# A change to a kernel

A Trainium2 kernel in raw Bass. Each change is traced through the code before it is run; then its result is given, and at the end why.

## The inputs

From the reference program:

~~~python
D_MODEL = 1024
BATCH = 1
SEQ = 256
DEPTH = 2
GRID_W = 64
CTX_LEN = 256
HEAD_DIM = 64
ATTN_WIDTH = D_MODEL // 2
N_Q_HEADS = ATTN_WIDTH // HEAD_DIM
N_KV_HEADS = N_Q_HEADS // 4
GQA_GROUP = N_Q_HEADS // N_KV_HEADS
KV_WIDTH = N_KV_HEADS * HEAD_DIM
POOL_WINDOWS = (2, 4, 8, 16)
N_POOL_GROUPS = len(POOL_WINDOWS)
POOL_WIDTH = D_MODEL // 4
POOL_GROUP = POOL_WIDTH // N_POOL_GROUPS
N_FOURIER_GROUPS = 4
FOURIER_WIDTH = D_MODEL // 4
FOURIER_GROUP = FOURIER_WIDTH // N_FOURIER_GROUPS
MIX_WIDTH = ATTN_WIDTH + POOL_WIDTH + FOURIER_WIDTH
Q_END = ATTN_WIDTH
K_END = Q_END + KV_WIDTH
KV_END = K_END + KV_WIDTH
POOL_END = KV_END + POOL_WIDTH
IN_WIDTH = POOL_END + FOURIER_WIDTH
D_FF = -(-8 * D_MODEL // (3 * 256)) * 256
Q_BLOCK = 128
ROPE_THETA = 10000.0
EPS = 1e-6
DEPTH_2 = 1
D_MIX = D_MODEL
D_ATT = D_MIX // 2
ATT_HEAD_DIM = 64
ATT_HEADS = D_ATT // ATT_HEAD_DIM
D_MLSTM = D_MIX - D_ATT
MLSTM_HEADS = 4
MLSTM_HEAD_DIM = D_MLSTM // MLSTM_HEADS
def setup_inputs(seed=0):
    out = dict(first_inputs(seed))
    for name, value in second_inputs(seed + 1).items():
        if name != "x":
            out[name + "_2"] = value
    return out
def setup_inputs(seed=0):
    import zlib
    import numpy as np
    out = dict(_drawn_inputs(seed))
    spreads = {}
    factors = {'b_ada': 2.732,
     'g_mix': 4.772,
     'g_ffn': 2.847,
     'q_gain': 8.0,
     'k_gain': 8.0,
     'pool_scale': 6.508,
     'b_ada_2': 3.596,
     'norm1_g_2': 8.0,
     'conv_b_2': 64.0,
     'attn_out_g_2': 8.0,
     'mlstm_out_g_2': 8.0,
     'norm2_g_2': 8.0,
     'b_rg_2': 8.0,
     'b_re_2': 34.337,
     'norm_f_g_2': 8.755}
    for name, (base, spread) in spreads.items():
        noise = np.random.default_rng([zlib.crc32(name.encode()), seed]).standard_normal(out[name].shape)
        drawn = base * np.exp(spread * noise) if base else spread * noise
        out[name] = jnp.asarray(drawn.astype(out[name].dtype))
    for name, factor in factors.items():
        out[name] = (out[name] * factor).astype(out[name].dtype)
    return out
~~~

## The kernel

This version passes the check below. Parts that the changes do not touch are left out, as marked.

~~~python
import numpy as np
import concourse.bass as bass
from concourse import mybir
F32 = mybir.dt.float32
F32R = mybir.dt.float32r
BF16 = mybir.dt.bfloat16
I32 = mybir.dt.int32
U32 = mybir.dt.uint32
ALU = mybir.AluOpType
ACT = mybir.ActivationFunctionType
AX = mybir.AxisListType
D = 1024
KT = 8
NEG = -1.0e30
EPS = 1e-6
HALF = 11
N_EXP = 32
CAP = 32
N_EXTRA = 15
BATCH = 8
N_BLOCKS = N_EXP + N_EXTRA
# ... lines 22 to 96 left out
KB = 1024
BASE = 16512
SLOTS = 8
# ... lines 100 to 102 left out
        self.slot, self.landed, self.fill, self.used, self.after = slot, landed, fill, None, None
# ... lines 104 to 115 left out
        load.after, self.inside[k] = self.inside[k], load
# ... lines 117 to 120 left out
        self.parts, self.n, self.N, self.out, self.pair, self.bank, self.after = parts, n, N, None, pair, None, None
def fm(ap, k):
    return ap.rearrange("p (k n) -> p k n", k=k)
def block_program(nc, A):
    def sem(name):
        return nc.alloc_semaphore(name)
    def at(name, shape, dt, off):
        return nc.alloc_sbuf_tensor_at(name, shape, dt, offset=BASE + off)
    oX, oH, oG, oR, oZ, oS, oW = 0, 16 * KB, 48 * KB, 92 * KB, 156 * KB, 176 * KB, 176 * KB + 9888
    o2 = oG + 16 * KB
    XT = at("XT", [128, KT, 512], F32, oX)
    HH = at("HH", [128, KT, 512], F32R, oH)
    HL = at("HL", [128, KT, 512], F32R, oH + 16 * KB)
# ... lines 134 to 143 left out
    ONES = at("ONES", [128, 128], F32, oS + 3072)
    VEC = at("VEC", [128, 304], F32, oS + 3584)
# ... lines 146 to 149 left out
    EB = at("EB", [128, 8], F32, oS + 8832)
# ... lines 151 to 159 left out
    MT = [at(f"MT{i}", [128, 512], F32, oH + 12 * KB + 2 * KB * i) for i in range(3)]
    MU = [at(f"MU{i}", [128, 512], F32, oG + 38 * KB + 2 * KB * i) for i in range(3)]
    P1 = [at(f"P{i}", [128, 512], F32, o) for i, o in enumerate(
        (oH + 18 * KB, oH + 20 * KB, oH + 22 * KB, oH + 8 * KB, oH + 10 * KB))]
    PT = [at(f"PT{i}", [128, 4, 256], F32, oH + 24 * KB + 4 * KB * i) for i in range(2)]
# ... lines 165 to 183 left out
    PT2 = [at(f"PTB{j}", [128, 2, 256], F32, oG + (8 + 2 * j) * KB) for j in range(2)]
    RSA = at("RSA", [128, 256], F32, oG + 7 * KB)
    SQ = [at(f"SQ{j}", [128, 512], F32, oG + (12 + 2 * j) * KB) for j in range(2)]
    WT = at("WT", [128, 4, 256], F32, oZ)
    SWt = at("SWt", [128, 4, 256], F32, oZ + 4 * KB)
    QW = at("QW", [128, 4, 128], F32, oZ + 8 * KB)
    KW = at("KW", [128, 4, 128], F32, oZ + 10 * KB)
    CN = at("CN", [128, 4, 129], F32, oG + 4 * KB)
    HN = at("HN", [128, 4, 2, 128], F32, oG + 12 * KB)
    DN = at("DN", [128, 4, 256], F32, o2)
    JK = XT[:, 0, 256:512]
    AO = [XT[:, 1 + p, 256:512] for p in range(4)]
    H2 = at("H2", [128, 8, 256], F32, o2)
    WR = at("WR", [128, 8, 36], F32, oZ + 16 * KB)
    RB = at("RB", [128, 36], F32, oZ + 16 * KB + 1152)
    RT = at("RT", [128, 1700], F32, oZ)
    INTS = at("INTS", [128, 32], I32, oZ + 6912)
    WS4 = at("WS4", [128, N_BLOCKS], F32, oZ + 7168)
    PW = at("PW", [128, 4, 128], F32, oZ + 8 * KB)
    QW2 = at("QW2", [128, 4, N_BLOCKS], F32, oZ + 10 * KB)
    DG = at("DG", [128, 4, 128], F32, oZ + 11 * KB)
    GSR = at("GSR", [128, 2, 256], F32, oZ + 14 * KB)
    H2T = at("H2T", [128, 2, 1024], F32, oG)
    G8T = at("G8T", [8, 128], F32, oG + 8 * KB)
    G2Q = at("G2Q", [128, 256], F32, oG + 9 * KB)
    NFB = at("NFB", [128, 1024], F32, oG + 10 * KB)
    XG = [at(f"XG{i}", [128, 8, 256], F32, oH + 8 * KB * i) for i in range(2)]
    SLOT = [at(f"SLOT{i}", [128, 2, 256], F32, oH + 16 * KB + 2 * KB * i) for i in range(2)]
    SB_T = [at(f"SBT{i}", [128, 256], F32, oH + 20 * KB + KB * i) for i in range(3)]
    U = [at(f"U{i}", [128, 256], F32, oH + 23 * KB + KB * i) for i in range(2)]
    SIL = at("SIL", [128, 4, 32], F32, oH + 25 * KB)
    HT = [at(f"HT{i}", [128, 4, 32], F32, oH + 26 * KB + 512 * i) for i in range(2)]
    Y = [at(f"Y{i}", [128, 256], F32, oH + 27 * KB + KB * i) for i in range(2)]
# ... lines 217 to 223 stand in the diff
    bd = RES[:, S_BD:S_COS]
    cos1, sin1 = RES[:, S_COS:S_SIN], RES[:, S_SIN:S_END]
    rb = TMP[7]
    V2 = 2
    d_ring = [sem(f"d_ring{k}") for k in range(SLOTS)]
    d_res, d_vec, d_wp, d_two, d_wr, d_out = (sem(n) for n in ("d_res", "d_vec", "d_wp", "d_two", "d_wr", "d_out"))
    s_init, s_vt, s_xt, s_x0, s_sc = (sem(n) for n in ("s_init", "s_vt", "s_xt", "s_x0", "s_sc"))
    s_amm, s_at, s_atr, s_mod = (sem(n) for n in ("s_amm", "s_at", "s_atr", "s_mod"))
    s_sqa, s_sqd, s_sum, s_ln, s_rstd, s_sg, s_t, s_affa, s_affp, s_hh, s_hl = (
        sem(n) for n in ("s_sqa", "s_sqd", "s_sum", "s_ln", "s_rstd", "s_sg", "s_t", "s_affa", "s_affp", "s_hh", "s_hl"))
    s_wh, s_wl, s_mm, s_xr = (sem(n) for n in ("s_wh", "s_wl", "s_mm", "s_xr"))
    s_evi, s_ztr, s_z = (sem(n) for n in ("s_evi", "s_ztr", "s_z"))
    s_hsq, s_hnm, s_hln, s_hex, s_hnd, s_rp, s_rope = (
        sem(n) for n in ("s_hsq", "s_hnm", "s_hln", "s_hex", "s_hnd", "s_rp", "s_rope"))
    s_sco, s_max, s_ex, s_rcp, s_nrm, s_tn, s_pt, s_pv = (
        sem(n) for n in ("s_sco", "s_max", "s_ex", "s_rcp", "s_nrm", "s_tn", "s_pt", "s_pv"))
    s_ot, s_gh, s_gl, s_mx, s_dm = (sem(n) for n in ("s_ot", "s_gh", "s_gl", "s_mx", "s_dm"))
    s_silu, s_gu, s_fh, s_fl = (sem(n) for n in ("s_silu", "s_gu", "s_fh", "s_fl"))
    s_tab, s_cs, s_cv, s_cvs, s_gt, s_ao, s_m2h, s_m2l, s_mla, s_mld, s_mlp = (
        sem(n) for n in ("s_tab", "s_cs", "s_cv", "s_cvs", "s_gt", "s_ao", "s_m2h", "s_m2l", "s_mla", "s_mld", "s_mlp"))
    s_rtp, s_rta, s_rtd, s_zero, s_close, s_g2, s_rs, d_nf = (
        sem(n) for n in ("s_rtp", "s_rta", "s_rtd", "s_zero", "s_close", "s_g2", "s_rs", "d_nf"))
# ... lines 246 to 252 stand in the diff
                                                  A[name][0].rearrange("(a p) d -> p a d", p=128)).then_inc(d_ring[k], 16))
    def column_load(src, c0, n):
        v = src.rearrange("(k p) n -> p k n", p=128)
        return ring.plan(lambda e, k: e.dma_start(fm(R[k][:, 0:8 * n], 8), v[:, :, c0:c0 + n]).then_inc(d_ring[k], 16))
    def down_load(src, k0, kn, c0):
        v = src.rearrange("(k p) n -> p k n", p=128)
        return ring.plan(lambda e, k: e.dma_start(fm(R[k][:, 0:kn * 256], kn), v[:, k0:k0 + kn, c0:c0 + 256])
                         .then_inc(d_ring[k], 16))
    def pair_rows(src):
        return [src[256 * g:256 * g + 256].rearrange("(k p) n -> p k n", p=64) for g in range(2)]
    def out_load(src, c0):
        lo, hi = pair_rows(src)
        rest = src[512:1024].rearrange("(k p) n -> p k n", p=128)
        def fill(e, k):
            dst = fm(R[k][:, :], 8)
            e.dma_start(dst[0:64, 0:4, :], lo[:, :, c0:c0 + 256]).then_inc(d_ring[k], 16)
            e.dma_start(dst[64:128, 0:4, :], hi[:, :, c0:c0 + 256]).then_inc(d_ring[k], 16)
            e.dma_start(dst[:, 4:8, :], rest[:, :, c0:c0 + 256]).then_inc(d_ring[k], 16)
        return ring.plan(fill, parts=3)
    def const_load(name, n):
        return ring.plan(lambda e, k: e.dma_start(R[k][:, 0:n], A[name]).then_inc(d_ring[k], 16), hold=True)
    tiles, ada = [], []
    ada_src = [A["w_ada"][0], A["w_ada"][1], A["w_ada_2"][0]]
    def ada_load(src):
        return ring.plan(lambda e, k: e.dma_start(R[k][:, :], src).then_inc(d_ring[k], 16))
    def plan_ada(n):
        for a in range(len(ada), len(ada) + n):
            c, k = 2048 * (a // 8 % 3), a % 8
            load = ada_load(ada_src[a // 24][128 * k:128 * k + 128, c:c + 2048])
            load.used = (s_amm, a + 1)
            ada.append(load)
    def plan_tiles(src, cols, N, fill=0, each=8):
        for j, c in enumerate(cols):
# ... lines 286 to 307 left out
    for i in range(2):
        N = 512 if i == 0 else 256
        first_of["in", i] = len(tiles)
        more = 2 if i == 0 else 0
# ... lines 312 to 315 left out
        plan_ada(more)
        consts.append((const_load("k_pool", 2048), const_load("k_mix", K_END)))
        plan_ada(more)
        plan_tiles(A["w_in"][i], [768, 896], N)
        plan_ada(2 * more)
        plan_tiles(A["w_in"][i], [1024, 1152], N)
        plan_ada(2 * more)
# ... lines 323 to 405 left out
        tile.after = last_in.get(tile.bank)
# ... lines 407 to 430 left out
    def dve_start(e):
        e.memset(ONES[:, :], 1.0).then_inc(s_init, 1)
        e.memset(WPF[:, :, :], 0.0).then_inc(s_init, 1)
        e.memset(EB[:, :], EPS).then_inc(s_init, 1)
# ... lines 435 to 484 left out
    def act_ada(e, b):
# ... lines 486 to 492 left out
        e.activation(AT[:, :], PS[6][:, :], ACT.Copy).then_inc(s_at, 1)
# ... lines 494 to 503 left out
    def dve_ada(e, b):
        which, c = b // 3, 16 * (b % 3)
        col = (V_BADA + 48 * which if which < 2 else V_BADA2) + c
        mod = MOD[:, which, c:c + 16, :].rearrange("p (g j) r -> p g j r", g=4)
        bias = VEC[:, col:col + 16].rearrange("p (g j) -> p g j", g=4).unsqueeze(3).to_broadcast([128, 4, 4, 3])
        e.wait_ge(s_atr, b + 1)
        e.tensor_tensor(mod, PS[7][:, :].rearrange("p (j g r) -> p g j r", j=4, g=4)[:, :, :, 0:3], bias, ALU.add).then_inc(s_mod, 1)
# ... lines 511 to 533 left out
    def pe_sum(e, n, k, N):
        e.wait_ge(s_sqd if k % 2 else s_sqa, 4 * n + k // 2 + 1)
        e.matmul(PS[5][:, 0:N], ONES[:, :], TMP[k % 4][:, 0:N], start=(k == 0), stop=(k == KT - 1)).then_inc(s_sum, 1)
    def act_warm(e, w):
        if w:
            e.wait_ge(s_warm, w)
        e.activation(EB[:, 1:2], ONES[:, 0:1], ACT.Ln).then_inc(s_warm, 1)
    def act_rstd(e, n, N, w):
        act_warm(e, w)
        e.wait_ge(s_sum, 8 * n + 8)
        e.activation(rb[:, 0:N], PS[5][:, 0:N], ACT.Ln, bias=EB[:, 0:1], scale=1.0 / D).then_inc(s_ln, 1)
        e.wait_ge(s_ln, n + 1)
        e.activation(rb[:, 0:N], rb[:, 0:N], ACT.Exp, scale=-0.5).then_inc(s_rstd, 1)
    def act_norm(e, n, N, pooled, cols, shift, dst=None):
        e.wait_ge(s_sg, n + 1)
        for k in range(KT):
# ... lines 550 to 552 left out
            e.activation(to[:, 0:cols], t[:, 0:cols], ACT.Identity, bias=shift(k), scale=SG[:, k, 0:1]).then_inc(s_affa, 1)
            if dst is None:
# ... lines 555 to 557 left out
                e.activation(HH[:, k, 0:N], t[:, 0:N], ACT.Copy).then_inc(s_hh, 1)
# ... lines 559 to 564 left out
    def dve_norm(e, n, N, scale, split=True, t0=None):
        scale(e)
# ... lines 567 to 591 left out
    def both_scales(n, i, j, v):
        return scale_of(n, SG[:, :, :], VEC[:, v:v + 8].unsqueeze(2).to_broadcast([128, 8, 2]), MOD[:, i, j:j + 8, 0:2],
# ... lines 594 to 606 left out
    OUT2_ROOMS = [held("WQ", fourth)] + [[at(f"WO{j}{x}", [128, 8, 128], F32R, oH + 8 * KB * j + 4 * KB * y)
# ... lines 608 to 650 left out
    def act_split(e, t):
# ... lines 652 to 656 left out
        for load, col, K in tiles[t].parts:
            e.wait_ge(d_ring[load.slot], load.landed)
            w, H = views(t, k0, load, col, K, room[t][0])
            last = e.activation(H, w, ACT.Copy)
# ... lines 661 to 720 left out
    def pe_linear(e, t0, n, xh, xl, ready, after=None, mid=None):
# ... lines 722 to 730 left out
    def linear(split, e, t0, n, after=None, begun=0, then=None):
# ... lines 732 to 749 left out
    def act_linear(e, t0, n, after=None, begun=0, then=None):
        linear(act_split, e, t0, n, after, begun, then)
    def dve_linear(e, t0, n, after=None, begun=0, then=None):
# ... lines 753 to 757 left out
    def dve_residual(e, t, key, i, j, gate, streams):
        e.wait_ge(s_mm, t + 1)
        for s in range(streams):
            sl = slice(256 * s, 256 * s + 256)
            col = V2 if i == 2 else s
            e.scalar_tensor_tensor(XT[:, j, sl], bank_of(t)[:, sl], MOD[:, i, gate + j, col:col + 1], XT[:, j, sl],
# ... lines 764 to 772 left out
    def act_in(e, i, j):
# ... lines 774 to 785 left out
        e.activation(dst, bank_of(t)[:, 0:N], ACT.Copy).then_inc(s_evi, 1)
# ... lines 787 to 816 left out
    def act_head_root(e, i, queries):
# ... lines 818 to 821 left out
        e.activation(root, sums, ACT.Ln, bias=EB[0:128 if queries else 32, 0:1], scale=1.0 / 64).then_inc(s_kq, 1)
        e.wait_ge(s_kq, c + 1)
        e.activation(root, root, ACT.Exp, scale=-0.5).then_inc(s_kq, 1)
    def dve_head_pick(e, i):
        e.wait_ge(s_mm, first_of["in", i] + 4)
        for h in range(2):
            e.tensor_reduce(HPR[:, h:h + 1], ident[:, 16 * h:128:32], AX.X, ALU.add).then_inc(s_hpk, 1)
        e.wait_ge(s_hpk, 4 * i + 2)
        for h in range(2):
            e.tensor_scalar(HPK[:, 64 * h:64 * h + 64], ONES[:, 0:64], HPR[:, h:h + 1], None, ALU.mult).then_inc(s_hpk, 1)
    def pe_head_spread(e, i, p):
# ... lines 833 to 843 left out
        for x in range(2):
            r = slice(64 * p - 64 + 32 * x, 64 * p - 32 + 32 * x)
# ... lines 846 to 944 left out
    A_LAYER, A_STREAM, A_KEYS = (0, 0, 1), (0, 1, 0), (4, 2, 4)
# ... lines 946 to 949 left out
    def pe_scores(e, A, s):
        i, st, m, a, n = A_LAYER[A], A_STREAM[A], s // 2, s % 2, 128 * A_KEYS[A]
        if a == 0 and st == 0:
# ... lines 953 to 958 left out
        for g in range(2):
            r = slice(64 * g, 64 * g + 64)
            q = QT[r, m, 256 * st + 128 * a:256 * st + 128 * a + 128]
            e.matmul(PS[g][:, 0:n], q, KTr[r, 256 * st:256 * st + n], start=True, stop=True).then_inc(s_sco, 1)
    def dve_max(e, A, s, g):
        v = 16 * A + 2 * s + g
        e.wait_ge(s_sco, v + 1)
        e.tensor_reduce(stats(v)[:, 0:1], PS[g][:, 0:128 * A_KEYS[A]], AX.X, ALU.max, negate=True).then_inc(s_max, 1)
    def act_exp(e, A, s, g):
# ... lines 968 to 971 left out
        e.activation(P1[v % 4][:, 0:n], PS[g][:, 0:n], ACT.Exp, bias=stats(v)[:, 0:1], accum_out=stats(v)[:, 1:2]).then_inc(s_ex, 1)
    def dve_divide(e, A, s, g):
        v, n = 16 * A + 2 * s + g, 128 * A_KEYS[A]
        st, P = stats(v), P1[v % 4]
        e.wait_ge(s_ex, v + 1)
        e.reciprocal(st[:, 2:3], st[:, 1:2]).then_inc(s_rcp, 1)
        e.wait_ge(s_rcp, v + 1)
        e.tensor_scalar(P[:, 0:n], P[:, 0:n], st[:, 2:3], None, ALU.mult).then_inc(s_nrm, 1)
# ... lines 980 to 990 left out
    def act_turned(e, A, s, g):
# ... lines 992 to 995 left out
        e.activation(PT[g][:, 0:nk, 128 * a:128 * a + 128], PS[2 + g][:, 0:128 * nk].rearrange("p (j n) -> p j n", n=128),
                     ACT.Copy).then_inc(s_pt, 1)
    def out_index(A, m):
        return (0, 4, 16)[A] + m
    def pe_values(e, A, m):
        i, st, nk = A_LAYER[A], A_STREAM[A], A_KEYS[A]
# ... lines 1002 to 1008 left out
        for j in range(nk):
            for g in range(2):
                mm = e.matmul(bank[64 * g:64 * g + 64, 0:256], Z[:, 2 * st + j, 64 * g:64 * g + 64], PT[g][:, j, :], start=(j == 0),
# ... lines 1012 to 1021 left out
        A, s = steps[x - 2]
# ... lines 1023 to 1070 left out
    def pe_scores2(e, s):
# ... lines 1072 to 1076 left out
        for j in range(a + 1):
            for g in range(2):
                r = slice(64 * g, 64 * g + 64)
# ... lines 1080 to 1083 left out
    def dve_max2(e, s):
        n = step2(s)[2]
        for g in range(2):
            v = 48 + 2 * s + g
            e.wait_ge(s_sco, v + 1)
            e.tensor_reduce(stats(v)[:, 0:1], PS[4 + g][:, 0:n], AX.X, ALU.max, negate=True).then_inc(s_max, 1)
    def act_exp2(e, s):
        n = step2(s)[2]
        for g in range(2):
# ... lines 1093 to 1096 left out
            e.activation(P2[v % 4][:, 0:n], PS[4 + g][:, 0:n], ACT.Exp, bias=stats(v)[:, 0:1], accum_out=stats(v)[:, 1:2])\
                .then_inc(s_ex, 1)
    def dve_divide2(e, s):
        n = step2(s)[2]
        for g in range(2):
            v = 48 + 2 * s + g
            e.wait_ge(s_ex, v + 1)
            e.reciprocal(stats(v)[:, 2:3], stats(v)[:, 1:2]).then_inc(s_rcp, 1)
# ... lines 1105 to 1117 left out
    def act_turned2(e, s):
# ... lines 1119 to 1122 left out
        for g in range(2):
            e.activation(PT2[g][:, 0:a + 1, 128 * a:128 * a + 128], PS[6][:, 256 * g:256 * g + n].rearrange("p (j n) -> p j n", n=128),
                         ACT.Copy).then_inc(s_pt, 1)
# ... lines 1126 to 1138 left out
    def act_out2(e, m):
        e.wait_ge(s_pv, 24 + 2 * m + 2)
        e.activation(AO[m], PS[7][:, 0:256], ACT.Copy).then_inc(s_ao, 1)
# ... lines 1142 to 1153 left out
    def pe_spread_a(e):
# ... lines 1155 to 1157 left out
        for m in range(4):
            r = slice(32 * m, 32 * m + 32)
# ... lines 1160 to 1164 left out
    def dve_out_copy(e, o, bank, scale=None):
# ... lines 1166 to 1168 left out
        if scale is None:
            e.tensor_copy(t[:, 0:256], bank[:, 0:256]).then_inc(s_ot, 1)
        else:
            e.tensor_scalar(t[:, 0:256], bank[:, 0:256], scale, None, ALU.mult).then_inc(s_ot, 1)
# ... lines 1173 to 1175 left out
    def dve_out(e, o, bank, m, lo, scale=None):
        dve_out_copy(e, o, bank, scale)
        dve_out_low(e, o, m, lo)
    def act_out(e, o, m, lo):
        e.wait_ge(s_ot, o + 1)
        e.activation(GH[:, m, lo:lo + 256], MU[o % 3][:, 0:256], ACT.Copy).then_inc(s_gh, 1)
# ... lines 1182 to 1201 left out
        for o, (S, x) in enumerate(MIX[i]):
# ... lines 1203 to 1231 left out
    def act_mixers(e, i):
        for o, (S, x) in enumerate(MIX[i]):
            if x in MX_COPY:
                n, c = 512 if x in (4, 7) else 256, mix_copy(i, S, x)
                e.wait_ge(s_mx, 20 * i + o + 1)
                e.activation(MT[c % 3][:, 0:n], PS[o % 4][:, 0:n], ACT.Copy).then_inc(s_dm, 1)
# ... lines 1238 to 1243 left out
    def dve_mixers(e, i):
        for o, (S, x) in enumerate(MIX[i]):
            if x in MX_OUT:
                j = MX_OUT[x]
                scale = VEC[:, V_PS + 2 * i + j:V_PS + 2 * i + j + 1] if j < 2 else None
                e.wait_ge(s_mx, 20 * i + o + 1)
                dve_out(e, mix_out(i, S, x), PS[o % 4], 4 + j, 256 * (S % 2), scale)
# ... lines 1251 to 1254 left out
    def act_gu(e, i, half, j):
# ... lines 1256 to 1263 left out
        else:
            e.wait_ge(s_gu, g + 1)
            e.activation(GH[:, m, 0:N], T, ACT.Copy).then_inc(s_fh, 1)
# ... lines 1267 to 1393 left out
    def pool_second(e):
        e.wait_ge(s_mx, 30)
        e.dma_start(POSI[:, :], A["positions_2"][0].partition_broadcast(128)).then_inc(d_two, 16)
        e.dma_start(EB[:, 2:4], A["k_two"][:, B_FREQ:B_FREQ + 2]).then_inc(d_two, 16)
        for j in range(2):
            e.dma_start(EB[0:4, 4 + j:5 + j], A["b_gate_2"][0][4 * j:4 * j + 4].rearrange("(h o) -> h o", o=1)).then_inc(d_two, 16)
# ... lines 1400 to 1404 left out
    def dve_angles(e):
# ... lines 1406 to 1408 left out
        e.tensor_scalar(ang, ang, EB[:, 2:3], None, ALU.mult).then_inc(s_tab, 1)
# ... lines 1410 to 1436 left out
    def act_copy2(e, j):
# ... lines 1438 to 1442 left out
        if name == "qa":
            e.activation(QA[:, m, :], src, ACT.Copy, scale=0.125).then_inc(s_evi, 1)
        elif name == "ka":
            e.activation(KA[:, m, :], src, ACT.Copy).then_inc(s_evi, 1)
        elif name in ("va", "v"):
# ... lines 1448 to 1450 left out
            e.activation(ZU[q % 2], src, ACT.Copy).then_inc(s_evi, 1)
        elif name == "o":
            e.activation(OM[:, m, :], src, ACT.Copy).then_inc(s_evi, 1)
        else:
            n, c = conv_of[j]
            e.activation(QKM[:, c, 3:259], src, ACT.Copy).then_inc(s_cv, 1)
            e.activation(QK2[:, c, :], src, ACT.Identity, bias=VEC[:, V_CB + c:V_CB + c + 1],
                         scale=VEC[:, V_CW + 24 + c:V_CW + 24 + c + 1]).then_inc(s_cv, 1)
# ... lines 1459 to 1484 left out
    def dve_gates(e):
        t = first_of["in2"] + 4
        e.wait_ge(s_mm, t + 1)
        for x, dst in enumerate((GI, GF)):
            e.tensor_scalar(dst[:, :], bank_of(t)[32 * x:32 * x + 4, 0:256], EB[0:4, 4 + x:5 + x], None, ALU.add).then_inc(s_gt, 1)
# ... lines 1490 to 1564 left out
    def dve_in2_end(e, j):
        if j == 5:
            e.memset(QKM[:, :, 0:3], 0.0).then_inc(s_tab, 1)
            for h in range(4):
                e.tensor_scalar(SEL[:, h, :], ONES[0:4, :], ident[0:4, h:h + 1], None, ALU.mult).then_inc(s_tab, 1)
# ... lines 1570 to 1607 left out
    def act_mixed2(e, m, src, done):
        e.wait_ge(*done)
        e.activation(M2H[:, m, :], src, ACT.Copy).then_inc(s_m2h, 1)
# ... lines 1611 to 1615 left out
    def act_gates(e):
# ... lines 1617 to 1619 left out
        e.activation(ab, ab, ACT.Exp, scale=-1.0).then_inc(s_mla, 1)
        e.wait_ge(s_mla, 2)
        e.activation(ab, ab, ACT.Ln, bias=ONES[0:4, 0:1]).then_inc(s_mla, 1)
    def act_gate_exps(e):
        e.wait_ge(s_mld, 9)
        e.activation(em, em, ACT.Exp, scale=-1.0).then_inc(s_mla, 1)
        e.activation(wi[:, 0:128], mm_[:, 128:256], ACT.Exp, bias=S1[:, 0:1], scale=-1.0).then_inc(s_mla, 1)
    def act_decay(e):
        for x in range(2):
            e.wait_ge(s_mld, 11 + x)
            e.activation(WT[:, 2 * x:2 * x + 2, :], WT[:, 2 * x:2 * x + 2, :], ACT.Exp).then_inc(s_mla, 1)
    def act_state(e, h):
        e.wait_ge(s_mc, h + 1)
        e.activation(CN[:, h, :], PS[3][:, 256:385], ACT.Copy).then_inc(s_mla, 1)
# ... lines 1634 to 1640 left out
    def act_roots(e):
        e.wait_ge(s_hnm, 5)
        e.activation(RSA[:, :], PS[4][:, 0:256], ACT.Ln, bias=EB[:, 0:1], scale=1.0 / 64).then_inc(s_hln, 1)
        act_head_log(e, 0)
        e.wait_ge(s_hln, 1)
        e.activation(RSA[:, :], RSA[:, :], ACT.Exp, scale=-0.5).then_inc(s_hex, 1)
        act_head_exp(e, 0)
    def act_head_log(e, h):
        ss = ST[:, 8 + 2 * h:12 + 2 * h]
        e.wait_ge(s_hq, 2 * h + 4)
        e.activation(ss, ss, ACT.Ln, bias=EB[:, 0:1], scale=1.0 / 128).then_inc(s_hr, 1)
    def act_head_exp(e, h):
        ss = ST[:, 8 + 2 * h:12 + 2 * h]
        e.wait_ge(s_hr, h + 1)
        e.activation(ss, ss, ACT.Exp, scale=-0.5).then_inc(s_hr, 1)
    def dve_gate_sums(e):
        ones4 = ONES[0:4, 0:128]
# ... lines 1658 to 1660 left out
        for c in range(2):
            sl = slice(128 * c, 128 * c + 128)
            e.tensor_tensor_scan(cum[:, sl], ones4, lf[:, sl], 0.0, ALU.mult, ALU.add).then_inc(s_mld, 1)
# ... lines 1664 to 1679 left out
    def dve_decay(e):
        e.wait_ge(s_mld, 10)
        for x in range(2):
            e.wait_ge(s_mlp, 2 + x)
            for h in (2 * x, 2 * x + 1):
                for c in range(2):
                    sl, p = slice(128 * c, 128 * c + 128), 256 * (h % 2) + 128 * c
                    last = e.scalar_tensor_tensor(WT[:, h, sl], PS[4 + x][:, p:p + 128], BC[:, 4 * c + h:4 * c + h + 1],
# ... lines 1688 to 1696 left out
    def dve_heads(e, h):
# ... lines 1698 to 1703 left out
        e.reciprocal(d, d).then_inc(s_num, 1)
# ... lines 1705 to 1738 left out
    def pe_weighted(e, h):
        e.wait_ge(*((s_mld, 12 + 3 * h) if h else (s_ao, 4)))
        e.wait_ge(s_cvs, 2 * h + 2)
        for c in range(2):
            sl = slice(128 * c, 128 * c + 128)
            last = e.matmul(PS[7][:, sl], QK2[:, 4 + h, sl], QK2[:, h, sl], start=True, stop=True)
        last.then_inc(s_mlp, 1)
        e.transpose(PS[7][:, 256:384], QK2[:, 4 + h, 0:128], ident).then_inc(s_mlp, 1)
    def pe_state(e, h):
# ... lines 1748 to 1751 left out
        e.matmul(PS[3][:, 384:385], KW[:, h, :], ONES[:, 0:1], start=True, stop=True).then_inc(s_mc, 1)
    def pe_heads(e, h):
# ... lines 1754 to 1759 left out
        for c in range(2):
            sl = slice(128 * c, 128 * c + 128)
            e.matmul(PS[5][:, sl], SWt[:, h, sl], VM[:, c, 128 * h:128 * h + 128], start=True, stop=(c == 0))
            if c:
                e.matmul(PS[5][:, sl], QW[:, h, :], CN[:, h, 0:128], start=False, stop=True)
        for c in range(2):
            sl = slice(128 * c, 128 * c + 128)
            last = e.matmul(PS[5][:, 256 + c:257 + c], SWt[:, h, sl], ONES[:, 0:1], start=True, stop=(c == 0))
# ... lines 1768 to 1851 left out
    TJ = at("TJ", [128, 2, N_EXTRA, 32], F32, oG + 14 * KB)
# ... lines 1853 to 1855 left out
    class Experts:
        def __init__(self, tag, base, n, rooms):
            self.base, self.n, self.rooms = base, n, rooms
            names = ("slot", "gath", "xg", "used", "u", "tu", "si", "h", "y", "st1", "st", "gb")
            (self.slot, self.gath, self.xg, self.used, self.u, self.tu, self.si, self.h, self.y, self.st1, self.st, self.gb) = (
                sem(f"s_{tag}_{name}") for name in names)
    LOADS = 6
# ... lines 1863 to 1867 left out
    X0 = Experts("e", 0, N_EXP, [])
    def expert_load(b, j):
        src, kn = expert_view(b, j)
        load = ring.plan(lambda e, k: e.dma_start(fm(R[k][:, :], kn), src).then_inc(d_ring[k], 16))
        load.used = (X0.used, LOADS * b + j + 1)
        X0.rooms.append((load.slot, d_ring[load.slot], load.landed))
    for b in range(N_EXP):
        for j in range(LOADS):
            expert_load(b, j)
    d_x = [sem(f"d_x{k}") for k in range(SLOTS)]
    X1 = Experts("x", N_EXP, N_EXTRA, [(l % SLOTS, d_x[l % SLOTS], 16 * (l // SLOTS + 1)) for l in range(LOADS * N_EXTRA)])
# ... lines 1879 to 1885 left out
    def pool_router(e):
# ... lines 1887 to 1892 left out
        e.dma_start(NFB[:, :], A["norm_f_g_2"].partition_broadcast(128)).then_inc(d_nf, 16)
    H2T_BANKS = (5, 6, 7, 5)
    def act_router(e):
        for q in range(4):
            a, hf = q // 2, q % 2
            e.wait_ge(s_rtp, 4 + q)
            e.activation(H2T[:, a, :].rearrange("t (k p) -> t p k", k=8)[:, 64 * hf:64 * hf + 64, :],
                         PS[H2T_BANKS[q]][:, :].rearrange("t (p k) -> t p k", k=8), ACT.Copy).then_inc(s_rta, 1)
            if q == 1:
                e.wait_ge(s_rtd, at_step["eg"])
                e.activation(EG, EG, ACT.Exp).then_inc(s_rta, 1)
        e.wait_ge(s_rtd, at_step["r1"])
        e.activation(R1, R1, ACT.Exp).then_inc(s_rta, 1)
    def pe_router(e):
# ... lines 1907 to 1939 left out
        e.matmul(PS[4][:, 32:64], ONES[:, :], A01[:, 0, :], start=False, stop=True)
        e.matmul(PS[4][:, 64:96], ONES[:, :], A01[:, 0, :], start=True, stop=False)
        e.matmul(PS[4][:, 64:96], ONES[:, :], A01[:, 1, :], start=False, stop=True).then_inc(s_rtp, 1)
    def pe_slots(e):
        e.wait_ge(s_rtd, at_step["dg"])
        e.wait_ge(X0.xg, 7)
        for q in range(4):
            e.matmul(PS[5][:, 0:N_BLOCKS], PW[:, q, :], QW2[:, q, :], start=(q == 0), stop=(q == 3))
        for q in range(4):
            c = 256 * (q % 2) + 128 * (q // 2)
            last = e.matmul(PS[6][:, c:c + 128], ONES[:, :], DG[:, q, :], start=True, stop=True)
        last.then_inc(s_rtp, 1)
    def dve_router(e):
# ... lines 1953 to 1964 left out
        e.tensor_tensor(LG, PS[4][:, 0:72].rearrange("p (a n) -> p a n", a=2), RB[:, :].unsqueeze(1).to_broadcast([128, 2, 36]),
# ... lines 1966 to 1972 left out
        e.tensor_tensor(EG, LG[:, :, 0:4], MX[:, :, 0:1].to_broadcast([128, 2, 4]), ALU.subtract).then_inc(s_rtd, c.up())
        at_step["eg"] = c.n
        e.wait_ge(s_rtd, c.n)
        e.tensor_tensor(OG, iota[:, 0:4].unsqueeze(1).to_broadcast([128, 2, 4]), GIF.unsqueeze(2).to_broadcast([128, 2, 4]),
                        ALU.is_equal).then_inc(s_rtd, c.up())
        e.wait_ge(s_rtd, c.n)
        for a in range(2):
            e.tensor_tensor(EP[:, a, :].rearrange("p (j g) -> p j g", g=4), LG[:, a, 4:36].rearrange("p (g j) -> p j g", g=4),
                            OG[:, a, :].unsqueeze(1).to_broadcast([128, 8, 4]), ALU.mult).then_inc(s_rtd, c.up())
        e.wait_ge(s_rtd, c.n)
        e.tensor_reduce(E8, EP.rearrange("p a (j g) -> p a j g", g=4), AX.X, ALU.add).then_inc(s_rtd, c.up())
# ... lines 1984 to 1989 left out
        e.scalar_tensor_tensor(IDF, GIF.unsqueeze(2).to_broadcast([128, 2, 2]), 8.0, IDF, ALU.mult, ALU.add).then_inc(s_rtd, c.up())
        e.wait_ge(s_rtd, c.n)
        e.tensor_tensor(AA, iota[:, 0:32].unsqueeze(1).to_broadcast([128, 4, 32]),
                        IDF.rearrange("p a k -> p (a k)").unsqueeze(2).to_broadcast([128, 4, 32]), ALU.is_equal)\
# ... lines 1994 to 2002 left out
        e.tensor_tensor(PR.rearrange("p (a k) n -> p a k n", a=2), A4,
                        PC[:, 0:64].rearrange("p (a n) -> p a n", a=2).unsqueeze(2).to_broadcast([128, 2, 2, 32]), ALU.mult)\
# ... lines 2005 to 2007 left out
        e.tensor_reduce(PP, PR, AX.X, ALU.add).then_inc(s_rtd, c.up())
# ... lines 2009 to 2012 left out
        e.tensor_tensor_scan(TX, ONES[:, 0:32], IND, 0.0, ALU.mult, ALU.add).then_inc(s_rtd, c.up())
# ... lines 2014 to 2019 left out
        e.scalar_tensor_tensor(BS[:, 1, :], XI, float(N_EXP - 1), iota[:, 0:32], ALU.add, ALU.subtract).then_inc(s_rtd, c.up())
        e.scalar_tensor_tensor(POS, BIG, float(-CAP), PP, ALU.mult, ALU.add).then_inc(s_rtd, c.up())
        e.wait_ge(s_rtd, c.n)
        e.tensor_tensor(PR, AA, BS[:, 1, :].unsqueeze(1).to_broadcast([128, 4, 32]), ALU.mult).then_inc(s_rtd, c.up())
        e.wait_ge(s_rtd, c.n)
        e.tensor_reduce(S1b, PR, AX.X, ALU.add).then_inc(s_rtd, c.up())
# ... lines 2026 to 2033 left out
        for g in range(6):
            e.tensor_scalar(GSB[:, g, :], GS, float(-BATCH * CAP * g), None, ALU.add).then_inc(s_rtd, c.up())
            if g == 0:
                e.wait_ge(s_rtd, c.n)
                dve_slots(e, X0, 0)
        e.wait_ge(s_rta, 6)
        e.tensor_scalar(RD, R1, 1.0, None, ALU.add).then_inc(s_rtd, c.up())
        e.tensor_reduce(GW, EG, AX.X, ALU.add).then_inc(s_rtd, c.up())
# ... lines 2042 to 2044 left out
        e.reciprocal(WGT[:, :, 0], GW).then_inc(s_rtd, c.up())
# ... lines 2046 to 2059 left out
    def dve_extras(e):
        c = Count(at_step["end"])
        number = iota[:, 0:N_EXTRA].unsqueeze(2).to_broadcast([128, N_EXTRA, 32])
        def by_expert(ap):
            return ap.unsqueeze(1).to_broadcast([128, N_EXTRA, 32])
        e.tensor_tensor(TJ[:, 0, :, :], number, by_expert(XI), ALU.is_ge).then_inc(s_rtd, c.up())
        e.tensor_tensor(TJ[:, 1, :, :], by_expert(TX), number, ALU.is_gt).then_inc(s_rtd, c.up())
        e.tensor_scalar(EIA[:, 15:30], iota[:, 0:N_EXTRA], EIA[:, 30:31], None, ALU.is_lt).then_inc(s_rtd, c.up())
# ... lines 2068 to 2072 left out
        e.tensor_reduce(EIA[:, 0:15], TJ[:, 0, :, :], AX.X, ALU.add).then_inc(s_rtd, c.up())
        e.wait_ge(s_rtd, c.n)
        e.tensor_copy(INTS[:, 0:31], EIA[:, 0:31]).then_inc(s_ints, 1)
    def dve_slots(e, X, B):
        S, g = SLOT[B % 2], X.base // BATCH + B
# ... lines 2078 to 2087 left out
    def pe_gather(e, X, B, k):
        e.wait_ge(X.slot, 4 * B + 4)
        if X is X0 and B == 0 and k == 0:
# ... lines 2091 to 2098 left out
    def act_gather(e, X, B, k):
# ... lines 2100 to 2102 left out
        e.activation(XG[B % 2][:, k, :], gather_bank(B, k)[:, 0:256], ACT.Copy).then_inc(X.xg, 1)
# ... lines 2104 to 2107 left out
    def pe_gate_up(e, X, b):
        e.wait_ge(X.xg, 8 * (b // BATCH) + 8)
        if b:
            e.wait_ge(X.u, b)
        x = XG[b // BATCH % 2][:, :, CAP * (b % BATCH):CAP * (b % BATCH) + CAP]
        for hf in range(2):
            w = [fm(landed(e, X, b, 2 * hf)[:, :], 4), fm(landed(e, X, b, 2 * hf + 1)[:, :], 4)]
            for k in range(4):
                for g in range(4):
                    mm = e.matmul(PS[4][32 * g:32 * g + 32, 0:256], x[:, 4 * hf + k, :], w[g // 2][:, k, 256 * (g % 2):256 * (g % 2) + 256],
                                  start=(hf == 0 and k == 0), stop=(hf == 1 and k == 3))
                    if k == 3 and g % 2:
                        mm.then_inc(X.used, 1)
    def act_gate_up(e, X, b):
        e.wait_ge(X.used, LOADS * b + 4)
        if b >= 2:
            e.wait_ge(X.tu, b - 1)
        e.activation(U[b % 2][:, :], PS[4][:, 0:256], ACT.Copy).then_inc(X.u, 1)
    def pe_turned(e, X, b):
        e.wait_ge(X.u, b + 1)
        if b:
            e.wait_ge(X.h, b)
        elif X is X0:
            e.wait_ge(s_rtd, at_step["end"])
        for q in range(2):
            last = e.transpose(PS[5][:, 128 * q:128 * q + 128], U[b % 2][:, 128 * q:128 * q + 128], ident)
        last.then_inc(X.tu, 1)
# ... lines 2135 to 2138 left out
    def act_hidden(e, X, b):
        e.wait_ge(X.tu, b + 1)
        if b:
            e.wait_ge(X.h, b)
        e.activation(by_chunk(SIL[:, :, :]), turned_part(0), ACT.Silu).then_inc(X.si, 1)
    def dve_hidden(e, X, b):
        e.wait_ge(X.si, b + 1)
        if b >= 2:
            e.wait_ge(X.used, LOADS * (b - 1))
        e.tensor_tensor(by_chunk(HT[b % 2][:, :, :]), turned_part(1), by_chunk(SIL[:, :, :]), ALU.mult).then_inc(X.h, 1)
    def pe_down(e, X, b):
        e.wait_ge(X.h, b + 1)
        if b:
            e.wait_ge(X.y, b)
        for hf in range(2):
            w = fm(landed(e, X, b, 4 + hf)[:, :], 2)
            for k in range(2):
                for g in range(4):
                    mm = e.matmul(PS[6][32 * g:32 * g + 32, 0:256], HT[b % 2][:, 2 * hf + k, :], w[:, k, 256 * g:256 * g + 256],
                                  start=(hf == 0 and k == 0), stop=(hf == 1 and k == 1))
            mm.then_inc(X.used, 1)
    def dve_down(e, X, b):
        e.wait_ge(X.used, LOADS * b + 6)
        if b >= 2:
            e.wait_ge(X.gb, b - 1)
        e.scalar_tensor_tensor(Y[b % 2][:, :], PS[6][:, 0:256], WS4[:, X.base + b:X.base + b + 1], G2Q[:, :], ALU.mult, ALU.mult)\
            .then_inc(X.y, 1)
    def dve_places(e, X, b):
        T, p = SB_T[b % 3], PM[:, X.base + b:X.base + b + 1]
        if b >= 3:
            e.wait_ge(X.gb, b - 2)
        e.tensor_scalar(T[:, :], GSR[:, 0, :], p, None, ALU.is_equal).then_inc(X.st1, 1)
        e.wait_ge(X.st1, b + 1)
        e.scalar_tensor_tensor(T[:, :], GSR[:, 1, :], p, T[:, :], ALU.is_equal, ALU.add).then_inc(X.st, 1)
    def pe_back(e, X, b):
        if b < 0:
            return
        e.wait_ge(X.y, b + 1)
        e.wait_ge(X.st, b + 1)
        for a in range(2):
            for g in range(4):
                r = slice(32 * g, 32 * g + 32)
                last = e.matmul(PS[g][:, 256 * a:256 * a + 256], SB_T[b % 3][r, 128 * a:128 * a + 128], Y[b % 2][r, :], start=False,
                                stop=False)
        last.then_inc(X.gb, 1)
    def batches(X):
# ... lines 2185 to 2224 stand in the diff
            b, j = l // LOADS, l % LOADS
            if l >= SLOTS:
                e.wait_ge(X1.used, l - SLOTS + 1)
            if j == 0:
                regs[b] = (e.value_load(INTS[0:1, b:b + 1], min_val=0, max_val=N_EXP - 1),
                           e.value_load(INTS[0:1, 15 + b:16 + b], min_val=0, max_val=1))
            expert, on = regs[b]
            src = w_src[(0, 1, 0, 1, 2, 2)[j]][bass.ds(expert, 1)]
            if j < 4:
                v, kn = src.rearrange("a (p k) n -> p (a k) n", k=8)[:, 4 * (j // 2):4 * (j // 2) + 4, :], 4
            else:
                v, kn = src.rearrange("a (k p) n -> p (a k) n", p=128)[:, 2 * (j - 4):2 * (j - 4) + 2, :], 2
# ... lines 2237 to 2276 stand in the diff
            dve_start(e)
            for k in range(KT):
                e.wait_ge(s_x0, k + 1)
                dve_square(e, 0, k, 512)
            dve_ada(e, 0)
            dve_layer(e, 0)
# ... lines 2283 to 2291 stand in the diff
            for k in range(0, KT, 2):
                e.wait_ge(s_x0, k + 1)
                act_square(e, 0, k, 512)
            act_rstd(e, 0, 512, 0)
            act_ada(e, 0)
            act_layer(e, 0)
# ... lines 2298 to 2306 stand in the diff
            for k in range(KT):
                pe_sum(e, 0, k, 512)
            for a in range(8):
                pe_ada(e, a)
            pe_ada_turn(e, 0)
            pe_layer(e, 0)
# ... lines 2313 to 2321 stand in the diff
            pool_norm(e, 0, lambda k: MOD[:, 0, k, 1:2])
            pool_mixer_weights(e, 1)
            pool_norm(e, 1, lambda k: MOD[:, 0, 24 + k, 1:2])
            pool_norm(e, 2, lambda k: MOD[:, 1, k, 1:2])
# ... lines 2326 to 2332 stand in the diff
                load.fill(e, load.slot)
            load_vectors(e, 1)
            for load in ring.loads[2:]:
                if load.fill is not None and load.after is not None:
# ... lines 2337 to 2347 stand in the diff
            e.wait_ge(d_res, 16)
            e.wait_ge(d_vec, N_VEC)
            e.wait_ge(d_wp, 256)
            e.wait_ge(d_two, 80)
            e.wait_ge(d_wr, 64)
_INS = ("x", "c", "ctx", "c_ctx", "w_ada", "b_ada", "g_mix", "g_ffn", "w_in", "q_gain", "k_gain", "w_pool",
        "pool_scale", "w_four", "w_out", "w_gate_up", "w_down", "c_2", "positions_2", "w_ada_2", "b_ada_2",
        "norm1_g_2", "w_in_2", "b_gate_2", "conv_w_2", "conv_b_2", "attn_out_g_2", "mlstm_out_g_2", "w_out_2",
        "norm2_g_2", "w_rg_2", "b_rg_2", "w_re_2", "b_re_2", "w1_2", "w3_2", "w2_2", "norm_f_g_2")
_OUTS = [((1, 256, 1024), "float32")]
def kernel(**inputs):
    import numpy as _np
    import concourse.bacc as _bacc
    from concourse import mybir as _mybir
    from concourse.bass_utils import run_bass_kernel_spmd as _run
    nc = _bacc.Bacc("TRN2", target_bir_lowering=False, num_devices=1)
    arrays, args = {}, {}
    for name, a in [(n, inputs[n]) for n in _INS] + sorted(constants().items()):
        a = _np.ascontiguousarray(a)
        arrays[f"in_{name}_dram"] = a
        args[name] = nc.dram_tensor(f"in_{name}_dram", a.shape, _mybir.dt.from_np(a.dtype), kind="ExternalInput").ap()
    shape, dtype = _OUTS[0]
    args["out"] = nc.dram_tensor("out_0_dram", shape, _mybir.dt.from_np(_np.dtype(dtype)), kind="ExternalOutput").ap()
    block_program(nc, args)
    r = _run(nc, [arrays], core_ids=[0])
    return r.results[0]["out_0_dram"]
~~~

## The check

Each version is built for the chip and then run in the instruction-level simulator with its race detector on. The run must end, and the outputs must be finite and agree with the reference within bounds. A version can fail by a data race, a semaphore race, a deadlock, NaN or inf, wrong values, a read of memory that it has not written, or a refusal by the build. The simulator fills memory that was never written with NaN and refuses most reads of bytes that still belong to an earlier tile.

## Change 1, to the kernel above

~~~diff
--- before.py
+++ after.py
@@ -217,7 +217,7 @@
     ZERO = at("ZERO", [128, 512], BF16, o2 + 12 * KB)
     SS = at("SS", [128, 2, 4], F32, oH + 29 * KB)
     RS = at("RS", [128, 2], F32, oH + 29 * KB + 64)
-    JUNK = [at(f"JUNK{i}", [128, 256], F32, oH + 16 * KB + KB * i) for i in range(8)]
+    JUNK = [at(f"JUNK{i}", [128, 256], F32, oH + KB * i) for i in range(8)]
     OUT = at("OUT", [128, 2, 1024], F32, oR + 24 * KB)
     PS = [nc.alloc_psum_tensor(f"ps{i}", [128, 512], F32) for i in range(8)]
     ident = RES[:, S_ID:S_BD]
@@ -246,7 +246,7 @@
     s_mc, s_mn, s_num, s_hq, s_hr, s_hf, s_mt = (sem(n) for n in ("s_mc", "s_mn", "s_num", "s_hq", "s_hr", "s_hf", "s_mt"))
     s_cvt, s_warm, s_wd = sem("s_cvt"), sem("s_warm"), sem("s_wd")
     s_kq, s_hbc, s_hpk = sem("s_kq"), sem("s_hbc"), sem("s_hpk")
-    s_ints, s_join, s_fsq, s_fr, s_fo = (sem(n) for n in ("s_ints", "s_join", "s_fsq", "s_fr", "s_fo"))
+    s_ints, s_fsq, s_fr, s_fo, s_half = (sem(n) for n in ("s_ints", "s_fsq", "s_fr", "s_fo", "s_half"))
     ring = Ring(SLOTS)
     def token_load(name):
         return ring.plan(lambda e, k: e.dma_start(R[k][:, :].rearrange("p (a d) -> p a d", a=2),
@@ -2185,40 +2185,50 @@
         return -(-X.n // BATCH)
     def gathers(X, b):
         return [(b // BATCH + 1, b % BATCH)] if b // BATCH + 1 < batches(X) else []
-    def pe_experts(e, X):
+    LAST = N_EXP - 1
+    def pe_experts(e, X, stop):
         for k in range(8):
             pe_gather(e, X, 0, k)
         if X is X0:
             pe_slots(e)
-        for b in range(X.n):
+        for b in range(stop):
             pe_gate_up(e, X, b)
             pe_back(e, X, b - 1)
             pe_turned(e, X, b)
             for B, k in gathers(X, b):
                 pe_gather(e, X, B, k)
             pe_down(e, X, b)
-        pe_back(e, X, X.n - 1)
-    def act_experts(e, X):
+    def pe_last(e):
+        pe_gate_up(e, X0, LAST)
+        pe_turned(e, X0, LAST)
+        pe_back(e, X0, LAST - 1)
+        pe_down(e, X0, LAST)
+    def act_experts(e, X, stop):
         for k in range(8):
             act_gather(e, X, 0, k)
-        for b in range(X.n):
+        for b in range(stop):
             act_gate_up(e, X, b)
             act_hidden(e, X, b)
             for B, k in gathers(X, b):
                 act_gather(e, X, B, k)
-    def dve_experts(e, X):
+    def act_last(e):
+        act_gate_up(e, X0, LAST)
+        act_hidden(e, X0, LAST)
+    def dve_block(e, X, b):
+        dve_places(e, X, b)
+        dve_hidden(e, X, b)
+        dve_down(e, X, b)
+    def dve_experts(e, X, stop):
         if X is X1:
             dve_slots(e, X, 0)
         else:
             e.wait_ge(s_rtd, at_step["end"])
-        for b in range(X.n):
+        for b in range(stop):
             if b == 4 and X is X0:
                 dve_extras(e)
             if b % BATCH == 0 and b // BATCH + 1 < batches(X):
                 dve_slots(e, X, b // BATCH + 1)
-            dve_places(e, X, b)
-            dve_hidden(e, X, b)
-            dve_down(e, X, b)
+            dve_block(e, X, b)
     def sp_extras(e):
         regs = {}
         for l in range(LOADS * N_EXTRA):
@@ -2237,40 +2247,88 @@
             e.dma_start(fm(R[l % SLOTS][:, :], kn), v, cond=on).then_inc(d_x[l % SLOTS], 16)
         for k in range(SLOTS):
             e.wait_ge(d_x[k], 16 * len(range(k, LOADS * N_EXTRA, SLOTS)))
-    def when_crowded(e, program):
+    def where_crowded(e, alone, crowded):
         e.wait_ge(s_ints, 1)
+        more = e.value_load(INTS[0:1, 30:31], min_val=0, max_val=N_EXTRA)
+        with e.If(more < 1):
+            alone(e)
+        with e.Else():
+            crowded(e)
+    def pe_alone(e):
+        pe_last(e)
+        e.wait_ge(X0.y, LAST + 1)
+        e.wait_ge(X0.st, LAST + 1)
+        for g in range(4):
+            r = slice(32 * g, 32 * g + 32)
+            for a in range(2):
+                last = e.matmul(PS[g][:, 256 * a:256 * a + 256], SB_T[LAST % 3][r, 128 * a:128 * a + 128], Y[LAST % 2][r, :],
+                                start=False, stop=(a == 1))
+            last.then_inc(s_close, 1)
+    def pe_crowded(e):
+        pe_last(e)
+        pe_back(e, X0, LAST)
         e.wait_ge(X0.gb, N_EXP)
-        more = e.value_load(INTS[0:1, 30:31], min_val=0, max_val=N_EXTRA)
-        with e.If(more > 0):
-            program(e)
-            e.wait_ge(X1.gb, N_EXTRA)
-            e.sem_inc(s_join, 1)
-        with e.Else():
-            e.sem_inc(s_join, 1)
-    def pe_final(e):
-        e.wait_ge(s_join, 5)
+        pe_experts(e, X1, N_EXTRA)
+        pe_back(e, X1, N_EXTRA - 1)
         for g in range(4):
             e.matmul(PS[g][:, :], ZERO[:, 0:128], ZERO[:, :], start=False, stop=True).then_inc(s_close, 1)
-    def act_final(e):
+    def act_alone(e):
+        act_last(e)
+        act_final(e, X0, N_EXP)
+    def act_crowded(e):
+        act_last(e)
+        e.wait_ge(X0.gb, N_EXP)
+        act_experts(e, X1, N_EXTRA)
+        act_final(e, X1, N_EXTRA)
+    def dve_alone(e):
+        dve_block(e, X0, LAST)
+        dve_final(e)
+    def dve_crowded(e):
+        dve_block(e, X0, LAST)
+        e.wait_ge(X0.gb, N_EXP)
+        dve_experts(e, X1, N_EXTRA)
+        dve_final(e)
+    def sp_alone(e):
+        e.wait_ge(s_fo, 5)
+        e.dma_start(A["out"][0][0:128, :], OUT[:, 0, :]).then_inc(d_out, 16)
+        e.wait_ge(d_out, 32)
+    def sp_crowded(e):
+        e.wait_ge(X0.gb, N_EXP)
+        sp_extras(e)
+        sp_alone(e)
+    def act_final(e, X, n):
+        e.wait_ge(X.si, n)
+        e.activation(EB[:, 1:2], ONES[:, 0:1], ACT.Sqrt).then_inc(s_fr, 1)
         for g in range(4):
             e.wait_ge(s_close, g + 1)
             for a in range(2):
                 e.activation(JUNK[2 * g + a][:, :], PS[g][:, 256 * a:256 * a + 256], ACT.Square, accum_out=SS[:, a, g:g + 1])\
                     .then_inc(s_fsq, 1)
+        e.wait_ge(s_rs, 3)
+        e.activation(RS[:, :], RS[:, :], ACT.Sqrt).then_inc(s_fr, 1)
+        e.wait_ge(s_fr, 2)
+        e.wait_ge(s_fo, 4)
+        e.activation(OUT[:, 1, 0:512], OUT[:, 1, 0:512], ACT.Copy, scale=RS[:, 1:2]).then_inc(s_half, 1)
+        e.wait_ge(s_half, 1)
+        e.wait_ge(s_fo, 6)
+        e.dma_start(A["out"][0][128:256, :], OUT[:, 1, :]).then_inc(d_out, 16)
+    def dve_final(e):
+        e.wait_ge(d_nf, 16)
+        for g in range(4):
+            e.wait_ge(s_fsq, 2 * g + 2)
+            sl = slice(256 * g, 256 * g + 256)
+            e.tensor_tensor(OUT[:, :, sl], PS[g][:, :].rearrange("p (a n) -> p a n", a=2),
+                            NFB[:, sl].unsqueeze(1).to_broadcast([128, 2, 256]), ALU.mult).then_inc(s_fo, 1)
+            if g == 3:
+                e.tensor_reduce(RS[:, :], SS[:, :, :], AX.X, ALU.add).then_inc(s_rs, 1)
         e.wait_ge(s_rs, 1)
-        e.activation(RS[:, :], RS[:, :], ACT.Ln, bias=EB[:, 0:1], scale=1.0 / D).then_inc(s_fr, 1)
-        e.wait_ge(s_fr, 1)
-        e.activation(RS[:, :], RS[:, :], ACT.Exp, scale=-0.5).then_inc(s_fr, 1)
-    def dve_final(e):
-        e.wait_ge(s_fsq, 8)
-        e.tensor_reduce(RS[:, :], SS[:, :, :], AX.X, ALU.add).then_inc(s_rs, 1)
+        e.tensor_scalar(RS[:, :], RS[:, :], 1.0 / D, EPS, ALU.mult, ALU.add).then_inc(s_rs, 1)
+        e.wait_ge(s_rs, 2)
+        e.reciprocal(RS[:, :], RS[:, :]).then_inc(s_rs, 1)
         e.wait_ge(s_fr, 2)
-        e.wait_ge(d_nf, 16)
-        for a in range(2):
-            for g in range(4):
-                sl = slice(256 * g, 256 * g + 256)
-                e.scalar_tensor_tensor(OUT[:, a, sl], PS[g][:, 256 * a:256 * a + 256], RS[:, a:a + 1], NFB[:, sl], ALU.mult, ALU.mult)\
-                    .then_inc(s_fo, 1)
+        e.wait_ge(s_fo, 4)
+        e.tensor_scalar(OUT[:, 0, :], OUT[:, 0, :], RS[:, 0:1], None, ALU.mult).then_inc(s_fo, 1)
+        e.tensor_scalar(OUT[:, 1, 512:1024], OUT[:, 1, 512:1024], RS[:, 1:2], None, ALU.mult).then_inc(s_fo, 1)
     with nc.Block() as block:
         @block.vector
         def _(e):
@@ -2283,9 +2341,8 @@
             dve_layer(e, 1)
             dve_second(e)
             dve_router(e)
-            dve_experts(e, X0)
-            when_crowded(e, lambda e: dve_experts(e, X1))
-            dve_final(e)
+            dve_experts(e, X0, LAST)
+            where_crowded(e, dve_alone, dve_crowded)
         @block.scalar
         def _(e):
             act_start(e)
@@ -2298,9 +2355,8 @@
             act_layer(e, 1)
             act_second(e)
             act_router(e)
-            act_experts(e, X0)
-            when_crowded(e, lambda e: act_experts(e, X1))
-            act_final(e)
+            act_experts(e, X0, LAST)
+            where_crowded(e, act_alone, act_crowded)
         @block.tensor
         def _(e):
             pe_start(e)
@@ -2313,9 +2369,8 @@
             pe_layer(e, 1)
             pe_second(e)
             pe_router(e)
-            pe_experts(e, X0)
-            when_crowded(e, lambda e: pe_experts(e, X1))
-            pe_final(e)
+            pe_experts(e, X0, LAST)
+            where_crowded(e, pe_alone, pe_crowded)
         @block.gpsimd
         def _(e):
             pool_mixer_weights(e, 0)
@@ -2326,7 +2381,6 @@
             pool_second(e)
             pool_squares_a(e)
             pool_router(e)
-            when_crowded(e, lambda e: None)
         @block.sync
         def _(e):
             for load in tok:
@@ -2337,11 +2391,7 @@
                     e.wait_ge(*load.after.used)
                 if load.fill is not None:
                     load.fill(e, load.slot)
-            when_crowded(e, sp_extras)
-            for a in range(2):
-                e.wait_ge(s_fo, 4 * a + 4)
-                e.dma_start(A["out"][0][128 * a:128 * a + 128, :], OUT[:, a, :]).then_inc(d_out, 16)
-            e.wait_ge(d_out, 32)
+            where_crowded(e, sp_alone, sp_crowded)
             e.wait_ge(d_nf, 16)
             for k in range(SLOTS):
                 e.wait_ge(d_ring[k], ring.counts[k])
~~~

### Trace

1. Hunks in order.
 - `JUNK` moves from oH+16 KB to oH+0..8 KB.
 - `s_join` goes and `s_half` is new.
 - The expert drivers take `stop`. Block 31 of X0 becomes `pe_last`, `act_last` and `dve_block`, and `dve_experts` calls `dve_block`.
 - `when_crowded` becomes `where_crowded`, with an `alone` or `crowded` program per engine.
 - `pe_alone` closes banks 0-3 with block 31's own matmuls. `pe_crowded` keeps the ZERO matmuls.
 - `act_final` and `dve_final` are rewritten: Sqrt plus reciprocal instead of Ln/Exp, `OUT` multiplied by `NFB` first and by `RS` later, row half 1 stored from ACT.
 - Block bodies pass stop 31. Pool loses its branch, and SP's stores move into its branches.

2. Moved JUNK. XG[0] is [128,8,256] F32, 8 KB at oH, so JUNK 0..7 cover exactly XG[0]. Is XG[0] still read? X0 has 4 batches, and batch 3 (blocks 24-31) reads XG[1]. XG[0] was last read by `pe_gate_up` of block 23. X1 has 2 batches; batch 1 is in XG[1]. The first JUNK write follows `e.wait_ge(s_close, 1)`, raised by a PE matmul issued after all those reads, and the Trainium skill's TensorE page states that matmuls complete in program order. The old place overlapped SLOT, SBT and U[0]; PE still reads SB_T[1] for g=1..3 while ACT squares bank 0, so the new place is the one that avoids that overlap.

3. Do the counts meet in the split? The X0 loop runs b=0..30. After b=30, gb is 30 (backs 0..29), u=31, tu=31, h and y head to 31, used=186. `pe_gate_up(31)` waits xg 32 and u≥31. `act_gate_up(31)` waits used≥190 and tu≥30. `pe_turned(31)` waits u≥32, h≥31. `pe_back(30)` waits y≥31, st≥31, and `dve_down(30)` needs used≥186 and gb≥29, both already reachable. `pe_down(31)` waits h≥32, y≥31.
 DVE: `dve_places(31)` needs gb≥29; `dve_hidden(31)` needs si≥32 and used≥180; `dve_down(31)` needs used≥192 and gb≥30. No cycle appears. Moving turned ahead of back changes no PS[5] hazard, because h≥31 covers both readers of the old contents.

4. Slots rotated in block 31. Places write SB_T[1], last read by back(28), which gb≥29 covers. Y[1] was read by back(29), covered by gb≥30. Gathers at b=31 would give batch 4, which is not below 4, so nothing was lost by stopping at 31. `dve_extras` at b=4 still runs and raises `s_ints`.

5. Branching. `more < 1` selects alone, and every participating engine reads the same INTS[0:1,30:31] after `s_ints` 1, so the engines agree. Pool takes no part in either branch, and with `s_join` gone nothing printed waits for it to join.

6. `pe_alone`. It waits y≥32 and st≥32, then for each g issues a=0 and a=1, with the increment on a=1. The operands match `pe_back`'s. Does in-order completion cover a=0? Yes, as in step 2. The flag is `stop=(a == 1)`, so columns 0:256 get no stop of their own, whereas the ZERO matmul closed all 512. The Trainium skill says `last_mm` has no observable effect and that the bank is the unit of a zero region. If the stop closes per bank, ACT's read of columns 0:256 is fine; a finer bookkeeping by the simulator is not shown. Values are unaffected.

7. PSUM banks at the tail. ACT reads PS[g] after s_close g+1, while PE writes PS[g+1] onward. DVE reads PS[g] after s_fsq 2g+2, that is, after both ACT squares of that bank; ACT is then in a later bank. No two engines share a bank.

8. OUT is 8 KB at oR+24 KB, inside the ring area. Its first write follows s_fsq 2, hence s_close 1, hence every weight read on PE in either branch. Could a load still arrive? The body of `landed` is left out, but each block's matmuls call it for every one of the six loads; in crowded the X1 rooms run through all 90 loads on d_x. No load remains.

9. Self-ordered chain. The reduce raises s_rs to 1 after s_fsq 8 (g=3 waits 2·3+2). The scale and EPS add raise 2 after wait 1. The reciprocal raises 3 after wait 2. ACT waits 3 and takes Sqrt in place: sqrt(1/(mean+eps)), the right factor. s_fr is 1 from the warming Sqrt and 2 from this one, both ACT in FIFO order; every wait on 2 needs both.

10. Warming write to EB[:,1:2]: last written by earlier `act_warm` calls on ACT. `e.wait_ge(X.si, n)` waits on ACT's newest Silu (32, or 15 for X1), and ACT is strict FIFO. EB[:,0:1] is untouched; ONES has been written since the start.

11. OUT arithmetic. The `tensor_tensor` takes one PSUM and one SBUF input, both viewed [128,2,256], legal on DVE. NFB was loaded under d_nf 16. After s_fo 4, DVE scales OUT[:,0,:] (s_fo 5) and OUT[:,1,512:1024] (6); ACT scales OUT[:,1,0:512] after s_fo 4 and s_fr 2. The pieces are disjoint and RS is only read by then.

12. Stores. SP waits s_fo 5 and stores half 0. ACT waits s_half 1 and s_fo 6, then stores half 1; ACT is an HWDGE issuer. Could d_out 32 be reached early by a mixture? The two transfers add exactly 32 in total, so only both complete reach it.

13. Crowded. Each of PE, ACT, DVE, SP waits X0.gb 32 before X1 work, which preserves the old barrier before R, SLOT and XG are reused. PE runs `pe_back(e, X1, 14)`, then ZERO closes. ACT waits X1.si 15 and then s_close, after the last PE work. SP finishes the d_x waits, then stores. The dropped wait on X1.gb 15 is covered by s_close in PE order.

14. Weighing. No race, count error or illegal operand was found. The riskiest new access is ACT's square of PS[0] into JUNK over XG[0] while PE is still on banks 1-3; `e.wait_ge(s_close, g + 1)` with in-order matmuls closes it. What is left open is the bookkeeping of the half-bank stop in step 6. The forecast is a pass.

Verdict before the run: it passes the check (chance of passing: 83 in 100).

### Result

The version passed the check. It also gave the right result on a Trainium2 chip.

## Why change 1 passed

A near version failed with a data race:

~~~text
RaceCondition: Single-core race (core 0)
WRITE(JUNK5_184) without proper synchronization with prior op READ(SBT1_167) which is PE instruction #7908, but this WRITE is only synchronized with PE instructions through #7907.
Prior Instruction I-14799 :  PE Matmult out=[dt.float32@ps3_set:[[512, 128], [1, 256]]] in=[dt.float32@Y1_175_set+24576:[[256, 32], [1, 256]], dt.float32@SBT1_167_set+24576:[[256, 32], [1, 128]]] start_tensor_calc=False stop_tensor_calc=False tile_size=(32, 128) tile_position=(96, 0) 
[cut]
~~~

From that version to this one:

~~~diff
--- before.py
+++ after.py
@@ -218,5 +218,5 @@
     SS = at("SS", [128, 2, 4], F32, oH + 29 * KB)
     RS = at("RS", [128, 2], F32, oH + 29 * KB + 64)
-    JUNK = [at(f"JUNK{i}", [128, 256], F32, oH + 16 * KB + KB * i) for i in range(8)]
+    JUNK = [at(f"JUNK{i}", [128, 256], F32, oH + KB * i) for i in range(8)]
     OUT = at("OUT", [128, 2, 1024], F32, oR + 24 * KB)
     PS = [nc.alloc_psum_tensor(f"ps{i}", [128, 512], F32) for i in range(8)]
~~~

The place where the change could most easily break is the overlap of ACT's squares with PE's closing matmuls. In `pe_alone` bank g closes with block 31's own matmuls, which read `SB_T[LAST % 3]`, that is `SB_T[1]`. After `e.wait_ge(s_close, g + 1)` ACT squares bank g while PE still reads `SB_T[1]` for later banks. `JUNK` must therefore avoid `SB_T[1]` and `Y[1]`. At `oH + KB * i` it covers oH to oH+8 KB, exactly `XG[0]`. That buffer's last PE readers are block 23, or X1 block 7 in the crowded branch, all issued before the first `s_close`, and matmuls complete in program order (skill page).

In the near version `JUNK[5]` lay at oH+21 KB, the bytes of `SB_T[1]`. It is written for g=2, a=1, after `s_close` 3, which covers PE only through #7907. The message's #7908 writes `ps3` from `SBT1` and `Y1`: the g=3, a=0 matmul.

The kernel before the change had the same `JUNK` address safely. Its `s_close` came from `ZERO` matmuls issued after `e.wait_ge(s_join, 5)`, and PE's own `s_join` step followed `e.wait_ge(X0.gb, N_EXP)` and, in the crowded branch, `e.wait_ge(X1.gb, N_EXTRA)`, so every read of `SB_T` was over.

The rule comes from the message: a wait orders a write only against PE instructions up to the one that raised the semaphore.

The trace in hindsight. The forecast was right. Step 2 decided it, by placing `JUNK` over `XG[0]` and naming the old overlap with `SB_T[1]`. Its remark "while ACT squares bank 0" is true of the timing but does not single out the conflict: at the old place bank 0 used `JUNK[0]` and `JUNK[1]`, at oH+16 and oH+17 KB, over `SLOT[0]`. The collision is `JUNK[5]`, written for bank 2 against bank 3's first matmul. The recounted waits in steps 3 and 4 hold. Step 8 rests on the left-out body of `landed` and the left-out definition of `R`. The doubt in step 6 about `stop=(a == 1)` is settled in the simulator by its pass; separately, the chip run gave the right result. No result shows that the crowded branch ran.

To carry over. When a closing barrier is replaced by per-bank increments on matmuls that still read operands, check each scratch buffer written after increment g against the operands of the matmuls for banks g+1 onward, by byte address.
